# A change to a kernel

A Trainium2 kernel in Tile. Each change is traced through the code before it is run; then its result is given, and at the end why.

## The inputs

From the reference program:

~~~python
D_MODEL = 1024
BATCH = 1
SEQ = 1024
DEPTH = 1
DEC_BATCH = 1
DEC_SEQ = 32
PAST_LEN = 512
CHUNK = 64
Q_BLOCK = 128
EPS = 1e-6
GLA_HEADS = 4
GLA_DK = D_MODEL // 2 // GLA_HEADS
GLA_DV = D_MODEL // GLA_HEADS
GLA_KEY = GLA_HEADS * GLA_DK
GLA_VAL = GLA_HEADS * GLA_DV
GLA_RANK = 16
GLA_TAU = 16.0
DIFF_HEADS = 8
DIFF_HD = D_MODEL // (2 * DIFF_HEADS)
DIFF_VD = 2 * DIFF_HD
DIFF_QK = DIFF_HEADS * 2 * DIFF_HD
DIFF_VAL = DIFF_HEADS * DIFF_VD
ROT_DIM = DIFF_HD // 4
ROPE_THETA = 500000.0
IN_SIZES = (GLA_KEY, GLA_KEY, GLA_VAL, GLA_RANK, GLA_VAL,
            DIFF_QK, DIFF_QK, DIFF_VAL, DIFF_VAL,
            D_MODEL, D_MODEL)
IN_TOTAL = sum(IN_SIZES)
IN_SPLITS = tuple(int(s) for s in np.cumsum(IN_SIZES)[:-1])
kernel_name = 'hybrid_gla_diffattn_stream_step'
F32 = jnp.float32
_drawn_inputs = setup_inputs
def setup_inputs(seed: int = 0) -> dict:
    key = jax.random.key(seed)
    ks = jax.random.split(key, 20)
    n = jax.random.normal
    return {
        'x_prompt': n(ks[0], (BATCH, SEQ, D_MODEL), F32),
        'x_sample': n(ks[1], (DEC_BATCH, DEC_SEQ, D_MODEL), F32),
        'cache_diff_k': n(ks[2], (DEPTH, DEC_BATCH, PAST_LEN, DIFF_HEADS, DIFF_VD), F32),
        'cache_diff_v': n(ks[3], (DEPTH, DEC_BATCH, PAST_LEN, DIFF_HEADS, DIFF_VD), F32),
        'state_gla': n(ks[4], (DEPTH, DEC_BATCH, GLA_HEADS, GLA_DK, GLA_DV), F32),
        'pre_norm_g': 1.0 + 0.05 * n(ks[5], (DEPTH, D_MODEL), F32),
        'w_in': n(ks[6], (DEPTH, D_MODEL, IN_TOTAL), F32) * D_MODEL ** -0.5,
        'gla_w_a2': n(ks[7], (DEPTH, GLA_RANK, GLA_KEY), F32) * GLA_RANK ** -0.5,
        'gla_b_a': 0.1 * n(ks[8], (DEPTH, GLA_KEY), F32),
        'gla_norm_g': 1.0 + 0.05 * n(ks[9], (DEPTH, GLA_DV), F32),
        'diff_lambda_q1': 0.1 * n(ks[10], (DEPTH, DIFF_HD), F32),
        'diff_lambda_k1': 0.1 * n(ks[11], (DEPTH, DIFF_HD), F32),
        'diff_lambda_q2': 0.1 * n(ks[12], (DEPTH, DIFF_HD), F32),
        'diff_lambda_k2': 0.1 * n(ks[13], (DEPTH, DIFF_HD), F32),
        'diff_subln_g': 1.0 + 0.05 * n(ks[14], (DEPTH, DIFF_VD), F32),
        'w_proj_gla': n(ks[15], (DEPTH, GLA_VAL, D_MODEL), F32) * GLA_VAL ** -0.5,
        'w_proj_diff': n(ks[16], (DEPTH, DIFF_VAL, D_MODEL), F32) * DIFF_VAL ** -0.5,
        'w_out': n(ks[17], (DEPTH, D_MODEL, D_MODEL), F32) * D_MODEL ** -0.5,
        'post_norm_g': 1.0 + 0.05 * n(ks[18], (DEPTH, D_MODEL), F32),
    }
def setup_inputs(seed=0):
    import zlib
    import numpy as np
    out = dict(_drawn_inputs(seed))
    spreads = {}
    factors = {}
    for name, (base, spread) in spreads.items():
        noise = np.random.default_rng([zlib.crc32(name.encode()), seed]).standard_normal(out[name].shape)
        drawn = base * np.exp(spread * noise) if base else spread * noise
        out[name] = __import__('jax').numpy.asarray(drawn.astype(out[name].dtype))
    for name, factor in factors.items():
        out[name] = (out[name] * factor).astype(out[name].dtype)
    return out
~~~

## The kernel

This version passes the check below. Parts that the changes do not touch are left out, as marked.

~~~python
import math
from contextlib import ExitStack, nullcontext
import numpy as np
import concourse.bass as bass
import concourse.tile as tile
from concourse import mybir
from concourse._compat import with_exitstack
from concourse.masks import make_identity
F32 = mybir.dt.float32
F32R = mybir.dt.float32r
I32 = mybir.dt.int32
AF = mybir.ActivationFunctionType
# ... lines 13 to 16 left out
P = 128
NP = 1024
NS = 32
T = NP + NS
D = 1024
KT = D // P
PAST = 512
GH, GDV = 4, 256
DH, HD = 8, 64
NQ = NP // P
EPS = 1e-6
WC = 352
CHUNKS = [(c * WC, WC) for c in range(T // WC)]
TAU = 16.0
GATE_LIM = 60.0
LAM_INIT = 0.8 - 0.6 * math.exp(0.0)
LEVELS = [64, 32, 16, 8, 4, 2, 1]
# ... lines 34 to 48 stand in the diff
        self.t = 0.0
        self.at = {}
        self.banks = {k: [0.0] * n for k, n in banks.items()}
        self.held = []
    def mark(self, event):
        self.at[event] = self.t
    def free(self, tag, latency):
        self.held.remove(tag)
        self.banks[tag].append(self.t + latency)
    def divide(self, banks):
        assert not self.held
        self.banks = {k: [self.t] * n for k, n in banks.items()}
    def _ready(self, step):
        _, needs, banks = step
        r = max([self.at.get(e, math.inf) + lat for e, lat in needs], default=0.0)
# ... lines 64 to 68 left out
    def run(self, heads, until=lambda: False):
# ... lines 70 to 72 left out
        while not until():
# ... lines 74 to 77 left out
            pick = next((i for i, r in enumerate(ready) if r <= self.t), None)
# ... lines 79 to 82 left out
            cost, _, banks = heads[pick][1]
# ... lines 84 to 93 left out
def hybrid_step_kernel(ctx: ExitStack, tc: tile.TileContext, a):
    nc = tc.nc
    mm = nc.tensor.matmul
    act = nc.scalar.activation
    ve = nc.vector
    dma = nc.sync.dma_start
    st = nc.sync.dma_start
    def pool(name, bufs=1, **kw):
        return tc.alloc_tile_pool(name=name, bufs=bufs, **kw)
    dram = ctx.enter_context(tc.tile_pool(name="dram", bufs=1, space=DRAM))
    cst = ctx.enter_context(tc.tile_pool(name="cst", bufs=1))
# ... lines 105 to 118 left out
    def dbank(name):
        return bank_of("s", name)
    def tbank(name):
        return bank_of("t", name)
    def obank(name):
        return bank_of("o", name)
    divide(BANKS)
    ident = cst.tile([P, P], F32, name="ident")
    make_identity(nc, ident)
    eps = cst.tile([P, 1], F32, name="eps")
    ve.memset(eps, EPS)
    mhalf = cst.tile([P, 4], F32, name="mhalf")
    nc.gpsimd.memset(mhalf, -0.5)
    def rsqrt_mean(s, w, n, cnt):
        ve.tensor_scalar(s[0:w, 0:n], s[0:w, 0:n], 1.0 / cnt, EPS, op0=ALU.mult, op1=ALU.add)
# ... lines 134 to 143 stand in the diff
    ygd = dram.tile([KT, P, T], F32, name="ygd")
    ydd = dram.tile([KT, P, T], F32, name="ydd")
    thd = dram.tile([2, KT, P, T], F32, name="thd")
    ptd = dram.tile([KT, P, T], F32, name="ptd")
    msd = dram.tile([DH, NP], F32, name="msd")
    rsd = dram.tile([DH, NP], F32, name="rsd")
    def x_pair(name):
        return [xp.tile([P, n, 2, T], F32R, tag=f"x{n}", name=f"{name}{n}") for n in (6, 2)]
    X = x_pair("X")
    xs = [X[k // 6][:, k % 6] for k in range(KT)]
    wp = pool("wp", bufs=2)
    v1 = pool("v1")
    ssx = v1.tile([P, NQ + 1], F32, name="ssx")
    xrs = {}
    def norm_square(i):
        t0 = i * P
        w = P if i < NQ else NS
        xn = v1.tile([P, D], F32, tag="xn", bufs=2, name="xn")
        dma(xn[0:w], a["xn"][t0 : t0 + w, :])
        xr = v1.tile([P, KT, P], F32, tag="xr", bufs=2, name="xr")
        dma(xr[:, :, 0:w], a["xT"][i] if i < NQ else a["xTs"])
        if i == 0:
            dma(vecs, a["vecs"])
        s = ssx[0:w, i : i + 1]
        act(xn[0:w], xn[0:w], AF.Square, accum_out=s)
        rsqrt_mean(ssx[:, i : i + 1], w, 1, D)
        xrs[i] = xr
    def norm_scale(i):
        w = P if i < NQ else NS
        ps = tbank("ps_n")
        mm(ps[:, 0:w], ssx[0:w, i : i + 1].to_broadcast([w, P]), ident[0:w, 0:w], start=True, stop=True)
        return xrs[i], ps, i * P, w
    def norm_apply(xr, ps, t0, w, g):
        lo, n = (0, 6) if g == 0 else (6, 2)
        for k in range(lo, lo + n):
            ve.scalar_tensor_tensor(xr[:, k, 0:w], xr[:, k, 0:w], g_pre[:, k : k + 1], ps[:, 0:w],
                                    op0=ALU.mult, op1=ALU.mult)
        act(X[g][:, :, 0, t0 : t0 + w], xr[:, lo : lo + n, 0:w], AF.Copy)
    def norm_low(xr, ps, t0, w, g):
        lo, n = (0, 6) if g == 0 else (6, 2)
        ve.tensor_tensor(X[g][:, :, 1, t0 : t0 + w], xr[:, lo : lo + n, 0:w], X[g][:, :, 0, t0 : t0 + w].bitcast(F32),
                         op=ALU.subtract)
    def norm_tile(i):
        s = norm_scale(i)
        for step in (norm_apply, norm_low):
# ... lines 189 to 195 stand in the diff
    def sample_mm(ps, pair, wh, wl):
        mm(ps[0:64], pair[:, 0, :], wh[:, 0, :], start=True, stop=False)
        for k in range(KT):
# ... lines 199 to 206 stand in the diff
    def sample_tiled(ps, x, w):
        for k in range(KT):
            r = k % 4 * NS
            mm(ps[r : r + NS], x[:, k, :], w[:, k, :], start=k < 4, stop=k >= 4, tile_position=(0, r))
    def sample_sum(dst, ps):
        act(dst, ps[32:64], AF.Copy)
        for r in (0, 64, 96):
            ve.tensor_tensor(dst, ps[r : r + NS], dst, op=ALU.add)
    wrs = {}
    def value_weights(u):
        wr = wrs[u] = v1.tile([P, KT, 512], F32, tag="wr", name="wr")
        wh = v1.tile([P, KT, 512], F32R, tag="wh", bufs=2, name="wh")
        wl = v1.tile([P, KT, 512], F32R, tag="wl", bufs=2, name="wl")
        for k in range(0, KT, 2):
            k2 = slice(k, k + 2)
            dma(wr[:, k2], a["wv"][u, :, k2])
            yield wh, wl
            act(wh[:, k2], wr[:, k2], AF.Copy)
            yield wh, wl
            ve.tensor_tensor(wl[:, k2], wr[:, k2], wh[:, k2].bitcast(F32), op=ALU.subtract)
            yield wh, wl
    def value_tile(u, i, ps):
        t0 = i * P
        dst = (gvd if u < 2 else a["newv"])[:, (u % 2) * 512 : (u % 2) * 512 + 512]
        vo = v1.tile([P, 512], F32, tag="vo", bufs=2, name="vo")
        if i < NQ:
            act(vo, ps, AF.Copy)
            st(dst[t0 : t0 + P, :], vo)
        else:
            if u:
                sample_sum(vo[0:32], ps)
            else:
                act(vo[0:32], ps[32:64], AF.Copy)
                ve.tensor_tensor(vo[0:32], ps[0:32], vo[0:32], op=ALU.add)
            st(dst[NP:T, :], vo[0:32])
    def value_mm(i, wh, wl, meanwhile=lambda: None):
        ps = bank("ps_v")
# ... lines 244 to 290 left out
    with tc.manual_schedule(engines={E.PE, E.Activation, E.DVE, E.Pool}):
# ... lines 292 to 314 left out
        ps = bank("ps_v")
        def first(p, ks):
            for k in ks:
                mm(ps, xs[k][:, p == 1, 0:P], wv[p == 2][:, k, :], start=(p == k == 0), stop=(p == 2 and k == KT - 1))
        first(0, range(6))
        first(1, range(6))
# ... lines 321 to 324 left out
        for p, ks in ((0, (6, 7)), (1, (6, 7)), (2, range(8))):
            first(p, ks)
# ... lines 327 to 330 left out
        nxt = weights(1)
        for i in range(1, NQ + 1):
            value_tile(0, i - 1, ps)
            if i == NQ:
                xsm = sample_pair(xs, "xsm")
            def meanwhile():
                norm_tile(i + 1)
                if i < NQ - 1:
                    norm_square(i + 2)
                if i in (3, 4, 5, 6):
# ... lines 341 to 355 stand in the diff
        le = cst.tile([P, 2], F32, name="le")
        act(le, ls, AF.Exp)
        neglam = cst.tile([P, 1], F32, name="neglam")
        ve.tensor_tensor(neglam, le[:, 1:2], le[:, 0:1], op=ALU.subtract)
        ve.tensor_scalar(neglam, neglam, LAM_INIT, None, op0=ALU.subtract)
        coef = cst.tile([P, 1], F32, name="coef")
        ve.memset(coef, 1.0)
        for r in (32, 96):
            ve.tensor_copy(coef[r : r + 32], neglam[r : r + 32])
        wv = nxt
    for u in range(1, 4):
        ps = bank("ps_v")
        sample_tiled(ps, xsw, wrs[u])
        value_tile(u, NQ, ps)
        nxt = list(value_weights(u + 1))[-1] if u < 3 else None
        for i in range(NQ):
# ... lines 372 to 375 left out
    v1.release()
    tp = pool("tp", side="right", reuse_waits="tile")
    divide(BANKS_GLA)
    S = Order({tag: n for tag, (n, _) in BANKS_GLA.items()})
    def odd(pl, k, n, **kw):
        return pl.tile([P, k * n + 32], F32R, **kw)[:, 16 : 16 + k * n].rearrange("p (k n) -> p k n", k=k)
    def wtile(b):
        wr = wp.tile([P, KT, P], F32, tag="wr", bufs=1, name="wr")
        dma(wr, a["w128"][b])
        wh = odd(wp, KT, P, tag="wh", name="wh")
        act(wh, wr, AF.Copy)
        wl = odd(wp, KT, P, tag="wl", name="wl")
        nc.gpsimd.tensor_tensor(wl, wr, wh.bitcast(F32), op=ALU.subtract)
        return wh, wl
    def proj(w, src, evac):
        wh, wl = w
        for t0, n in CHUNKS:
            ps = bank("ps_w")
            for k in range(KT):
                mm(ps[:, :n], wh[:, k, :], src[k][:, 0, t0 : t0 + n], start=(k == 0), stop=False)
                mm(ps[:, :n], wl[:, k, :], src[k][:, 0, t0 : t0 + n], start=False, stop=False)
                mm(ps[:, :n], wh[:, k, :], src[k][:, 1, t0 : t0 + n], start=False, stop=(k == KT - 1))
            evac(ps[:, :n], slice(t0, t0 + n))
    def fill(jobs, src):
        w = wtile(jobs[0][0])
        for ji, (b, event, begin, needs) in enumerate(jobs):
            wh, wl = w
            evac = done = None
            for t0, n in CHUNKS:
                ps = None
                for k in range(KT):
                    if k % N["fill"] == 0:
                        yield 0.45 * N["fill"], (needs if ps is None else []), (["pj"] if ps is None else [])
                        if evac is None:
                            if ji + 1 < len(jobs):
                                w = wtile(jobs[ji + 1][0])
                            evac, done = begin()
                        if ps is None:
                            ps = bank("ps_w")
                    mm(ps[:, :n], wh[:, k, :], src[k][:, 0, t0 : t0 + n], start=(k == 0), stop=False)
                    mm(ps[:, :n], wl[:, k, :], src[k][:, 0, t0 : t0 + n], start=False, stop=False)
                    mm(ps[:, :n], wh[:, k, :], src[k][:, 1, t0 : t0 + n], start=False, stop=(k == KT - 1))
                with tc.high_priority(offset=N["evac"]):
                    evac(ps[:, :n], slice(t0, t0 + n))
                S.free("pj", W["w_pj"])
            done()
            S.mark(event)
    def silu_into(dst):
        def evac(ps, sl):
            act(dst[:, sl], ps, AF.Tanh, scale=0.5)
            ve.scalar_tensor_tensor(dst[:, sl], dst[:, sl], 1.0, ps, op0=ALU.add, op1=ALU.mult)
        return evac
    def gate_job(b, w, j):
        def begin():
            th = rp.tile([P, T], F32, tag="gate", name="gate")
            return (lambda ps, sl: act(th[:, sl], ps, AF.Tanh, scale=0.5)), (lambda: st(thd[w, j], th))
        return b, ("gate", w, j), begin, []
# ... lines 433 to 438 stand in the diff
            store[h] = gp.tile([P, T], F32, tag=name, name=name)
            return (lambda ps, sl: act(store[h][:, sl], ps, AF.Copy, scale=scale)), (lambda: None)
        return b, (name, h), begin, needs
    def gla_silu_job(h, e):
        def begin():
            gsg[h, e] = tp.tile([P, T], F32, tag=f"sg{e}", name="sg")
            return silu_into(gsg[h, e]), (lambda: None)
        return BLK_GG + 2 * h + e, ("sg", h, e), begin, [(("gla", h - 1), 0.0)] if h else []
    def gla_prep(h):
        b = tp.tile([P, T], F32, tag="b", name="b")
        t1 = gp.tile([P, T], F32, tag="t1", name="t1")
        t2 = gp.tile([P, T], F32, tag="t2", name="t2")
        for t0, n in CHUNKS:
            yield 0.15, [], ["s"]
            sl = slice(t0, t0 + n)
            ps = dbank("ps_z")
# ... lines 455 to 457 left out
            S.free("s", W["z_s"])
        S.mark(("z", h))
        act(t1, t1, AF.Exp, scale=-1.0)
        act(t1, t1, AF.Ln, bias=1.0)
        ve.tensor_tensor(t2, t2, t1, op=ALU.subtract)
        for c0 in range(0, T, P):
            n = min(P, T - c0)
            ve.tensor_tensor_scan(b[:, c0 : c0 + n], ones[:, :n], t2[:, c0 : c0 + n], 0.0, op0=ALU.mult, op1=ALU.add)
        fm = gp.tile([P, 1], F32, tag="fm", name="fm")
        ve.tensor_reduce(fm, b, axis=AX.X, op=ALU.min)
        yield 0.1, [(("z", h), W["z"])], ["t"]
        pf = tbank("pf")
        nc.tensor.transpose(pf[0:1, 0:P], fm, ident)
        f1 = gp.tile([1, 1], F32, tag="f1", name="f1")
        ve.tensor_reduce(f1, pf[0:1, 0:P], axis=AX.X, op=ALU.min)
        fl = gp.tile([1, 1], I32, tag="fl", name="fl")
        ve.tensor_scalar(fl, f1, -TAU * GATE_LIM, None, op0=ALU.is_lt)
        S.free("t", W["pf_t"])
        act(t1, b, AF.Exp, scale=1.0 / TAU)
        ve.tensor_scalar(t2, b, -TAU * GATE_LIM, None, op0=ALU.max)
        act(t2, t2, AF.Exp, scale=-1.0 / TAU)
        yield 0.05, [(("q", h), W["gq"]), (("k", h), W["gk"])], []
        q, k = gq[h], gk[h]
        qh = gp.tile([P, T], F32R, tag="qh", bufs=2, name="qh")
        ql = gp.tile([P, T], F32R, tag="ql", bufs=2, name="ql")
        kh = gp.tile([P, T], F32R, tag="kh", name="kh")
        kl = gp.tile([P, T], F32R, tag="kl", name="kl")
        ve.tensor_tensor(t1, q, t1, op=ALU.mult)
        act(qh, t1, AF.Copy)
        ve.tensor_tensor(ql, t1, qh.bitcast(F32), op=ALU.subtract)
        ve.tensor_tensor(t2, k, t2, op=ALU.mult)
        act(kh, t2, AF.Copy)
        ve.tensor_tensor(kl, t2, kh.bitcast(F32), op=ALU.subtract)
# ... lines 491 to 506 left out
        ps = tbank("ps_as")
# ... lines 508 to 514 left out
    def gla_exact(h):
        q, k, b, qh, ql, ar, fl = gst8[h]
        en = mybir.EngineType
        pv = nc.gpsimd
        flag = nc.values_load(fl[0:1, 0:1], engines=[en.PE, en.Activation, en.Pool, en.SP], min_val=0, max_val=1)
        with tc.If(flag > 0):
            for li, half in enumerate(LEVELS + [0]):
                mask = gp.tile([P, P], F32, tag="sm", name="mask")
                dma(mask, a["masks"][li])
                if half:
# ... lines 525 to 530 left out
                    for dst, i0, i1, src in ((e1, bv, ref, q), (e2, ref, bv, k)):
                        dv = dst[:, :ncol].rearrange("p (c s) -> p c s", s=blk)
# ... lines 533 to 553 left out
    def gla_head(h):
        q, k, b, qh, ql, ar, fl = gst8[h]
        ah = gp.tile([P, 9, P], F32R, tag="ah", name="ah")
        al = gp.tile([P, 9, P], F32R, tag="al", name="al")
# ... lines 558 to 567 left out
        act(b, b, AF.Exp, scale=1.0 / TAU)
        ve.tensor_tensor(k, k, b, op=ALU.mult)
# ... lines 570 to 572 left out
        for c0, n, w in ((8, 1, NS), (0, 4, P), (4, 4, P)):
# ... lines 574 to 577 left out
            pv = ps[0:w, 0 : n * P].rearrange("p (c s) -> p c s", s=P)
# ... lines 579 to 583 left out
        def load_v(pr):
            n, w = (2, P) if pr < 4 else (1, NS)
            vr = tp.tile([P, 2, GDV], F32, tag="vr", name="vr")
            vh = gp.tile([P, 2, GDV], F32R, tag="vh", bufs=2, name="vh")
            vl = gp.tile([P, 2, GDV], F32R, tag="vl", bufs=2, name="vl")
            dma(vr[0:w, 0:n, :], gvd[pr * 2 * P : pr * 2 * P + n * w, h * GDV : (h + 1) * GDV]
                .rearrange("(c p) e -> p c e", p=w))
            act(vh[0:w, 0:n], vr[0:w, 0:n], AF.Copy)
            nc.gpsimd.tensor_tensor(vl[0:w, 0:n], vr[0:w, 0:n], vh[0:w, 0:n].bitcast(F32), op=ALU.subtract)
            S.mark(("v", h, pr))
            vq[pr] = vh, vl
        load_v(4)
        for grp in (2, 0, 1):
# ... lines 597 to 610 left out
            for c in cs:
# ... lines 612 to 616 left out
                vh, vl = vq[c // 2]
                vh, vl = vh[0:w, c % 2, :], vl[0:w, c % 2, :]
# ... lines 619 to 638 left out
                po = obank("po")
# ... lines 640 to 655 left out
            for e in range(2):
# ... lines 657 to 665 left out
                st(ygd[h * 2 + e, :, tsl], yt[:, : n * w])
        S.mark(("gla", h))
    gates = [(BLK_MB + j, 1, j) for j in range(KT)] + [(BLK_MA + j, 0, j) for j in range(KT)]
    first = lambda: tc.high_priority(offset=N["first"])
    PE = {mybir.EngineType.PE}
    def prep_thread():
        for h in range(GH):
            if h:
                yield 0.0, [(("kd", h - 1), 0.0)], []
            yield from gla_prep(h)
            yield 0.4, [(("a", h), W["a"])], []
            gla_exact(h)
            S.mark(("if", h))
    def gla_thread():
        for h in range(GH):
            yield 0.0, [(("if", h), 0.0)], []
            yield from gla_head(h)
    jobs = []
    for h in range(GH + 1):
        if h:
            jobs += [gla_silu_job(h - 1, 0), gla_silu_job(h - 1, 1)]
        if h < GH:
            jobs += [gla_job(BLK_GQ + h, h, gq, "q", float(P ** -0.5), [(("if", h - 1), 0.0)] if h else []),
                     gla_job(BLK_GK + h, h, gk, "k", 1.0, [(("kt", h - 1, 4), 0.0)] if h else [])]
        jobs += [gate_job(*gates.pop(0)) for _ in range(GATES_GLA[h])]
    with tc.manual_schedule(engines=PE):
        left = S.run([[gla_thread(), None, first], [prep_thread(), None, nullcontext],
                      [fill(jobs, xs), None, nullcontext]],
                     until=lambda: ("on", GH - 1, 1) in S.at and jobs[-1][1] in S.at)
    gp.release()
    divide(BANKS)
    S.divide({tag: n for tag, (n, _) in BANKS.items()})
    dp = pool("dp", reuse_waits="tile")
    ct = dp.tile([P, T], F32, name="ct")
    dma(ct, a["ropec"])
    stb = dp.tile([P, T], F32, name="stb")
# ... lines 702 to 710 stand in the diff
    smp = tp.tile([P, 32, NS], F32, tag="b", name="smp")
    pT = smp[:, 0:10, :].rearrange("p (c h) t -> p c h t", h=2)
    vsm = smp[:, 10:18, :].rearrange("p (h a) t -> p h (a t)", h=2)
    ys = smp[:, 18:20, :].rearrange("p a t -> p (a t)")
    def sam(n, h):
        return smp[:, 20 + 4 * n + h % 4, :]
    dqs, dks, dsg = {}, {}, {}
    def parts(n, cnt):
        return [slice(i * n // cnt, (i + 1) * n // cnt) for i in range(cnt)]
    SC = HD ** -0.5
    def rot_job(b, event, needs, split):
        def begin():
            r = dp.tile([P, T], F32, tag="rr", name="rr")
            def done():
                for m in range(2):
                    o = m * HD
                    dma(sw[o : o + 8], r[o + 8 : o + 16])
                    dma(sw[o + 8 : o + 16], r[o : o + 8])
                nc.gpsimd.tensor_tensor(sw, sw, stb, op=ALU.mult)
                for c in parts(T, N["rr"]):
                    ve.tensor_tensor(r[:, c], r[:, c], ct[:, c], op=ALU.mult)
                for c in parts(T, N["rr"]):
                    ve.tensor_tensor(r[:, c], r[:, c], sw[:, c], op=ALU.add)
# ... lines 734 to 814 stand in the diff
        ve.scalar_tensor_tensor(pt[0][:, 0:w], pt[0][:, 0:w], sm[:, 0:1], pt[1][:, 0:w], op0=ALU.mult, op1=ALU.add)
# ... lines 816 to 822 stand in the diff
            att = {}
            yield 0.0, [(("dq", h), 0.0), (("dk", h), 0.0)], []
            yield from diff_scores(h, 0, att)
            if fin is not None:
                yield from fin
            vr = tp.tile([P, NQ, P], F32, tag="sg1", name="vr")
            dma(vr, a["newv"][0:NP, h * P : h * P + P].rearrange("(c p) e -> p c e", p=P))
            vh = odd(dp, NQ, P, tag="vh", name="vh")
            vl = odd(dp, NQ, P, tag="vl", name="vl")
            act(vh, vr, AF.Copy)
            nc.gpsimd.tensor_tensor(vl, vr, vh.bitcast(F32), op=ALU.subtract)
            S.mark(("dv", h))
            osb = tp.tile([P, NP], F32, tag="o", name="osb")
            sqo = rp.tile([P, NP], F32, tag="gst", name="sqo")
            for i in range(NQ):
                g = i // 2
                if i + 1 < NQ:
                    yield from diff_scores(h, i + 1, att)
                p, lat = att.pop(i)
                if i % 2 == 0:
                    ah = dp.tile([P, NQ, 256], F32R, tag="ah", name="ah")
                    al = dp.tile([P, NQ, 256], F32R, tag="al", name="al")
                dsl = slice((i % 2) * P, (i % 2) * P + P)
                for j0 in range(0, i + 1, 4):
                    nj = min(4, i + 1 - j0)
                    yield 0.11 * nj, [(("p", h, i), lat)], ["t"]
                    ps = tbank("ps_t")
                    for j in range(j0, j0 + nj):
                        nc.tensor.transpose(ps[:, (j - j0) * P : (j - j0 + 1) * P], p[:, j * P : j * P + P], ident)
                    pv = ps[:, : nj * P].rearrange("p (c s) -> p c s", s=P)
                    act(ah[:, j0 : j0 + nj, dsl], pv, AF.Copy)
                    ve.tensor_tensor(al[:, j0 : j0 + nj, dsl], pv, ah[:, j0 : j0 + nj, dsl].bitcast(F32),
                                     op=ALU.subtract)
                    S.free("t", W["tr_t"])
# ... lines 857 to 874 stand in the diff
        def ctile(h, shape, name):
            return (tp, rp)[h % 2].tile(shape, F32, tag=("vr", "a2s")[h % 2], name=name)
        def load_k(h):
            kc = ctile(h, [P, PAST], "kc")
            dma(kc, a["cachek"][h])
            S.mark(("kc", h))
            return kc
        def load_v(h):
            vcs = ctile(h, [P, 4, P], "vcs")
            dma(vcs, a["cachev"][:, h * P : h * P + P].rearrange("(c p) e -> p c e", p=P))
            dma(vsm[0:NS, h % 2], a["newv"][NP:T, h * P : h * P + P])
            S.mark(("sv", h))
            return vcs
# ... lines 888 to 908 stand in the diff
            sm = tp.tile([P, 1], F32, tag="sm", name="sm")
            act(p, ps[:, 0:w], AF.Exp, bias=nm, accum_out=sm)
            S.free("s", W["ss_s"])
            r1 = tp.tile([P, 1], F32, tag="r1", name="r1")
            ve.reciprocal(r1, sm)
            ve.tensor_tensor(r1, r1, coef, op=ALU.mult)
            ve.tensor_scalar(p, p, r1, None, op0=ALU.mult)
            S.mark(("sp", h0))
            for c0, n, kw in ((0, 4, P), (4, 1, NS)):
                yield 0.11 * n, [(("sp", h0), W["sp"])], ["t"]
                pt = tbank("ps_st")
                for c in range(c0, c0 + n):
                    nc.tensor.transpose(pt[0:kw, (c - c0) * P : (c - c0 + 1) * P], p[:, c * P : c * P + kw], ident)
                pv = pt[0:kw, 0 : n * P].rearrange("p (c h m t) -> p c h m t", h=2, m=2, t=NS)
                act(pT[0:kw, c0 : c0 + n], pv[:, :, :, 0, :], AF.Copy)
                ve.tensor_tensor(pT[0:kw, c0 : c0 + n], pv[:, :, :, 1, :], pT[0:kw, c0 : c0 + n], op=ALU.add)
# ... lines 925 to 939 stand in the diff
            ve.tensor_scalar(os_, os_, ss, None, op0=ALU.mult)
            S.mark(("so", h0))
            yield 0.1, [(("so", h0), W["so"])], ["t"]
            pt = tbank("ps_so")
            nc.tensor.transpose(pt[:, 0:64], os_, ident[0:64, 0:64])
            for h in hs:
                y = ys[:, (h - h0) * NS : (h - h0 + 1) * NS]
                ve.scalar_tensor_tensor(y, pt[:, (h - h0) * NS : (h - h0 + 1) * NS], gs_half, sgs[h],
                                        op0=ALU.mult, op1=ALU.mult)
                st(ydd[h, :, NP:T], y)
            S.free("t", W["so_t"])
    jobs = []
    for h in range(-1, DH):
        need = [(("qk", h - 1), 0.0)] if h >= 1 else []
        n = GATES_DIFF[h + 1]
        if h + 1 < DH:
            jobs.append(rot_job(BLK_DQ + h + 1, ("dq", h + 1), need, split_q(h + 1)))
# ... lines 957 to 964 stand in the diff
                             [fill(jobs, xs), None, nullcontext]],
                     until=lambda: ("pv", DH - 1, 3) in S.at and jobs[-1][1] in S.at)
    dp.release()
    yp = pool("yp", reuse_waits="tile")
    ytiles = [yp.tile([P, 2, T], F32R, tag=f"y{k}", name=f"y{k}") for k in range(KT)]
    lp_ = pool("ldp", reuse_waits="tile")
    def ld(name):
        return lp_.tile([P, T], F32, tag="ld", bufs=3, name=name)
    def load_split(src, dst, stage, scale=lambda k, r: None):
        for k in range(KT):
            r = stage(k)
            dma(r, src[k])
            scale(k, r)
            y = dst[k]
            act(y[:, 0, :], r, AF.Copy)
            ve.tensor_tensor(y[:, 1, :], r, y[:, 0, :].bitcast(F32), op=ALU.subtract)
    load_split(ygd, ytiles, lambda k: ld("ygr"))
    tha = {}
    def load_tha(j):
        if j < KT:
            tha[j] = ld("tha")
            dma(tha[j], thd[0, j])
    def pg_evac(j):
        def evac(ps, sl):
            ve.scalar_tensor_tensor(tha[j][:, sl], tha[j][:, sl], 1.0, ps, op0=ALU.add, op1=ALU.mult)
        return evac
    def pg_first():
# ... lines 992 to 995 left out
        for j, k in sorted(((j, k) for j in range(2) for k in range(KT)), key=lambda e: (e[1] + N["lead"] * e[0], e[0])):
            yield 1.36, [(("qk", DH - 1), W["yg0"] + W["yg"] * k)], [] if b else ["pj", "pj", "s", "s"]
            if not b:
                d = [dbank("ps_w") for _ in range(2)]
# ... lines 1000 to 1014 left out
        yield from fill([pg_job(j) for j in range(2, KT)], ytiles)
    def pg_job(j):
        def begin():
            def done():
                st(ptd[j], tha[j])
                load_tha(j + 2)
            return pg_evac(j), done
        return BLK_PG + j, ("pg", j), begin, []
    with tc.manual_schedule(engines=PE):
        S.run(left + [[pg_first(), None, nullcontext]])
    tp.release()
# ... lines 1026 to 1028 left out
    dma(gpost, a["gpost"].to_broadcast([P, D]))
# ... lines 1030 to 1032 left out
    dma(rs, msd)
    act(rs, rs, AF.Ln, bias=eps[0:DH])
    act(rs, rs, AF.Exp, scale=-0.5)
    st(rsd, rs)
    rsb = {}
    def scale(k, r):
        if k % 2 == 0:
            rsb[0] = cp.tile([P, 2, NP], F32, tag="cwh", name="rsb")
            dma(rsb[0], rsd[k : k + 2, :].unsqueeze(0).to_broadcast([P, 2, NP]))
        ve.tensor_tensor(r[:, 0:NP], r[:, 0:NP], rsb[0][:, k % 2], op=ALU.mult)
    load_split(ydd, yd, lambda k: cp.tile([P, T], F32, tag=("cwr", "cwl")[k % 2], name="ydr"), scale)
    mg = []
    for j in range(KT):
        th = ld("thb")
        dma(th, thd[1, j])
        pt = ld("ptl")
        dma(pt, ptd[j])
        y = yp.tile([P, 2, T], F32R, tag=f"y{j}", name=f"m{j}")
        def evac(ps, sl, th=th, pt=pt, y=y):
            ve.scalar_tensor_tensor(th[:, sl], th[:, sl], 1.0, ps, op0=ALU.add, op1=ALU.mult)
            ve.tensor_tensor(pt[:, sl], pt[:, sl], th[:, sl], op=ALU.add)
            act(y[:, 0, sl], pt[:, sl], AF.Copy, scale=0.5)
# ... lines 1055 to 1061 stand in the diff
        wr = cp.tile([P, KT, 256], F32, tag="cwr", name="cwr")
        dma(wr, a["wout"][u])
        if u == 0:
            wh = cp.tile([P, KT, 256], F32R, tag="cwh", name="cwh")
            wl = cp.tile([P, KT, 256], F32R, tag="cwl", name="cwl")
        else:
            wh, wl = (C[:, n, 16 : 16 + KT * 256].rearrange("p (k n) -> p k n", k=KT) for n in (2 * u - 2, 2 * u - 1))
        for k in range(0, KT, 2):
            k2 = slice(k, k + 2)
            act(wh[:, k2], wr[:, k2], AF.Copy)
            ve.tensor_tensor(wl[:, k2], wr[:, k2], wh[:, k2].bitcast(F32), op=ALU.subtract)
# ... lines 1073 to 1078 stand in the diff
    ogw = [wp.tile([P, D], F32, tag=t, name=f"ogw{t}{n}") for t in ("wh", "wl") for n in range(2)]
    og += ogw
    ssq = op.tile([P, 9, 4], F32, name="ssq")
    for u in range(4):
        wh, wl = cw[u]
        csl = slice(u * 256, u * 256 + 256)
        raw = cp.tile([P, KT, 256], F32, tag="cwr", name="raw")
        dma(raw, a["wout"][u])
        for i in range(NQ + 1):
            t0 = i * P
            w = P if i < NQ else NS
            ps = (bank, dbank)[i % 2]("ps_c")[:, 0:256]
            if i < NQ:
                for k in range(KT):
                    mm(ps, mg[k][:, 0, t0 : t0 + P], wh[:, k, :], start=(k == 0), stop=False)
                    mm(ps, mg[k][:, 1, t0 : t0 + P], wh[:, k, :], start=False, stop=False)
                    mm(ps, mg[k][:, 0, t0 : t0 + P], wl[:, k, :], start=False, stop=(k == KT - 1))
                src = ps
            else:
                sample_tiled(ps, mgs, raw)
                tl = op.tile([NS, 256], F32, tag="tl", name="tl")
                sample_sum(tl, ps)
                src = tl
            sqj = op.tile([P, 256], F32, tag="sqj", name="sqj")
            act(sqj[0:w], src[0:w], AF.Square, accum_out=ssq[0:w, i, u : u + 1])
            ve.tensor_tensor(og[i][0:w, csl], src[0:w], gpost[0:w, csl], op=ALU.mult)
            if u == 3:
                xn = op.tile([P, D], F32, tag="xn", bufs=3, name="xn")
                dma(xn[0:w], a["xn"][t0 : t0 + w, :])
# ... lines 1108 to 1110 left out
                for half in (slice(0, 512), slice(512, D)):
                    ve.scalar_tensor_tensor(og[i][0:w, half], og[i][0:w, half], s1[0:w], xn[0:w, half],
                                            op0=ALU.mult, op1=ALU.add)
# ... lines 1114 to 1119 left out
_IN_OFF = np.cumsum([0, 512, 512, 1024, 16, 1024, 1024, 1024, 1024, 1024, 1024, 1024])
# ... lines 1121 to 1123 left out
def _shape_constants():
# ... lines 1125 to 1138 left out
    for h in LEVELS:
        same = (i[:, None] // (2 * h)) == (i[None, :] // (2 * h))
        first = (i[:, None] % (2 * h)) < h
# ... lines 1142 to 1145 left out
def kernel(**inputs):
# ... lines 1147 to 1151 left out
    gq, gk, gv, gr, gg, dq, dk, dv, dg, ma, mb = [w[:, _IN_OFF[i] : _IN_OFF[i + 1]] for i in range(11)]
# ... lines 1153 to 1189 left out
~~~

## The check

Each version is built for the chip and then run in the instruction-level simulator with its race detector on. The run must end, and the outputs must be finite and agree with the reference within bounds. A version can fail by a data race, a semaphore race, a deadlock, NaN or inf, wrong values, a read of memory that it has not written, or a refusal by the build. The simulator fills memory that was never written with NaN and refuses most reads of bytes that still belong to an earlier tile. Tile gives a tile its slot at its first write; tiles of one tag take their slots in the order in which the code first writes them, while other ready work may be reordered; a deadlock over slots is found when the kernel is built.

## Change 1, to the kernel above

~~~diff
--- before.py
+++ after.py
@@ -34,15 +34,15 @@
 BLK_GQ, BLK_GK, BLK_GG, BLK_DQ, BLK_DK, BLK_DG, BLK_MA, BLK_MB = 0, 4, 8, 16, 24, 32, 40, 48
 BLK_PG, BLK_PD = 56, 64
 GATES_GLA = [0, 1, 1, 1, 1]
-GATES_DIFF = [2, 1, 1, 1, 1, 1, 1, 2, 2]
-N = {"fin": 1, "rr": 3, "q": 2, "k": 4, "fill": 2, "first": 200, "evac": 1200, "lead": 2}
+GATES_DIFF = [1, 1, 1, 1, 1, 1, 1, 2, 3]
+N = {"rr": 3, "split": 2, "fill": 2, "first": 200, "evac": 1200, "lead": 2}
 W = {
     "w_pj": 1.5, "z_s": 6.02, "z": 15.1, "a": 0.07, "pf_t": 0.58, "gk": 0.6, "gq": 4.35, "qk": 8.01,
     "a_t": 1.14, "as_t": 0.79, "kd": 3.96, "kt_t": 0.3, "kt": 8.05, "v": 3.97, "s_s": 0.37, "st": 1.91,
     "po_o": 0.67, "sg": 0.65, "on": 6.76, "y_t": 0.64, "pv": 1.41, "m_o": 1.54, "dq": 7.76, "dk": 14.32,
-    "tr_t": 2.27, "dv": 5.65, "at": 2.45, "pv_o": 1.1, "sdg": 1.84, "sdk": 21.35, "kc": 7.45, "ss_s": 3.69,
+    "tr_t": 2.27, "dv": 5.65, "at": 2.45, "pv_o": 1.6, "sdg": 1.84, "sdk": 21.35, "kc": 7.45, "ss_s": 3.69,
     "sp": 7.1, "st_t": 1.14, "sv": 3.44, "spt": 0.43, "so_o": 3.58, "so": 4.1, "so_t": 0.72, "yg0": 4.48,
-    "yg": 1.18, "pg_b": 1.72, "sm": 1.98, "sm_w": 0.00141, "sm_s": 2.25, "p": 2.4, "p_w": 0.00204,
+    "yg": 1.18, "pg_b": 1.72, "p": 4.2, "p_w": 0.0042, "s_s0": 1.5, "s_w0": 0.0024, "s_s1": 0.3, "s_w1": 0.0012, "dg": 2.5,
 }
 class Order:
     def __init__(self, banks):
@@ -134,10 +134,6 @@
         nc.gpsimd.tensor_tensor(s[0:w, 0:n], s[0:w, 0:n], mhalf[0:w, 0:n], op=ALU.pow)
     one_h = cst.tile([P, P], F32, name="one_h")
     ve.memset(one_h, 1.0 / P)
-    causal = cst.tile([P, P], F32, name="causal")
-    ve.memset(causal, 1.0)
-    nc.gpsimd.affine_select(causal, causal, pattern=[[1, P]], compare_op=ALU.is_ge, fill=0.0,
-                            base=0, channel_multiplier=-1)
     vecs = cst.tile([P, 40], F32, name="vecs")
     g_pre, b_gate, g_gla, g_sub = vecs[:, 0:8], vecs[:, 8:12], vecs[:, 12:14], vecs[:, 14:15]
     gvd = dram.tile([T, D], F32, name="gvd")
@@ -189,7 +185,7 @@
             for g in range(2):
                 step(*s, g)
     def sample_pair(src, name):
-        t = cst.tile([P, KT, 2 * NS], F32R, tag="pair", name=name)
+        t = v1.tile([P, KT, 2 * NS], F32R, tag="pair", name=name)
         for k in range(KT):
             nc.gpsimd.tensor_copy(t[:, k, :].rearrange("p (s n) -> p s n", s=2), src[k][:, :, NP:T].bitcast(F32))
         return t
@@ -199,8 +195,8 @@
             mm(ps[0:32], pair[:, k, 0:NS], wl[:, k, :], start=False, stop=False)
         for k in range(1, KT):
             mm(ps[0:64], pair[:, k, :], wh[:, k, :], start=False, stop=(k == KT - 1))
-    def sample_whole(src, name):
-        t = cst.tile([P, 2, KT, NS], F32, tag="pair", name=name)[:, 0]
+    def sample_whole(src, pl, name):
+        t = pl.tile([P, 2, KT, NS], F32, tag="pair", name=name)[:, 0]
         for k in range(KT):
             nc.gpsimd.tensor_tensor(t[:, k], *(src[k][:, n, NP:T].bitcast(F32) for n in range(2)), op=ALU.add)
         return t
@@ -341,15 +337,15 @@
                     weights(3 if i < 6 else 2)
             ps = value_mm(i, *wv, meanwhile)
         value_tile(0, NQ, ps)
-        xsw = sample_whole(xs, "xsw")
+        xsw = sample_whole(xs, v1, "xsw")
         wgs = gate_weights()
         gg_half = cst.tile([P, 2], F32, name="gg_half")
         ve.tensor_scalar(gg_half, g_gla, 0.5, None, op0=ALU.mult)
         gs_half = cst.tile([P, 1], F32, name="gs_half")
         ve.tensor_scalar(gs_half, g_sub, 0.5 * (1.0 - LAM_INIT), None, op0=ALU.mult)
-        lv = cst.tile([P, 4, HD], F32, name="lv")
+        lv = v1.tile([P, 4, HD], F32, name="lv")
         dma(lv, a["lamv"].unsqueeze(0).to_broadcast([P, 4, HD]))
-        lp = cst.tile([P, 2, HD], F32, name="lp")
+        lp = v1.tile([P, 2, HD], F32, name="lp")
         ve.tensor_tensor(lp, lv[:, 0:2, :], lv[:, 2:4, :], op=ALU.mult)
         ls = cst.tile([P, 2], F32, name="ls")
         ve.tensor_reduce(ls, lp, axis=AX.X, op=ALU.add)
@@ -433,6 +429,10 @@
     gp = pool("gp", reuse_waits="tile")
     ones = gp.tile([P, P], F32, name="ones")
     ve.memset(ones, 1.0)
+    causal = gp.tile([P, P], F32, name="causal")
+    ve.memset(causal, 1.0)
+    nc.gpsimd.affine_select(causal, causal, pattern=[[1, P]], compare_op=ALU.is_ge, fill=0.0,
+                            base=0, channel_multiplier=-1)
     gq, gk, gsg, gst8 = {}, {}, {}, {}
     def gla_job(b, h, store, name, scale, needs):
         def begin():
@@ -702,9 +702,8 @@
     dma(stb, a["ropes"])
     sw = dp.tile([P, T], F32, name="sw")
     nc.gpsimd.memset(sw, 0.0)
-    for n, dt, tags in ((T, F32, ("rr",)), (NP, F32R, ("q00", "q10")), (NP, F32, ("p0", "p0", "p1")),
-                        (NP + 32, F32R, ("vh", "vl")), (NQ * 256, F32R, ("ah", "al")),
-                        (NP, F32R, ("k0", "k1", "kl0", "kl1", "q01", "q11"))):
+    for n, dt, tags in ((T, F32, ("rr", "sg")), (NP, F32R, ("qh0", "ql0", "kh0", "kl0", "qh1", "ql1", "kh1", "kl1")),
+                        (NP, F32, ("p0", "p0", "p1")), (NP + 32, F32R, ("vh", "vl")), (NQ * 256, F32R, ("ah", "al"))):
         for tag in tags:
             dp.tile([P, n], dt, tag=tag, bufs=tags.count(tag), name="first")
     qsam, ksam, sgs = {}, {}, {}
@@ -734,81 +733,65 @@
                 split(r)
             return (lambda ps, sl: act(r[:, sl], ps, AF.Copy)), done
         return b, event, begin, needs
+    def split(h, r, tag, scale):
+        hi = dp.tile([P, NP], F32R, tag=f"{tag}h{h % 2}", name=f"{tag}h")
+        lo = dp.tile([P, NP], F32R, tag=f"{tag}l{h % 2}", name=f"{tag}l")
+        for c in parts(NP, N["split"]):
+            act(hi[:, c], r[:, c], AF.Copy, scale=scale)
+            ve.scalar_tensor_tensor(lo[:, c], r[:, c], scale, hi[:, c].bitcast(F32), op0=ALU.mult, op1=ALU.subtract)
+        return hi, lo
     def split_q(h):
         def f(r):
-            q0 = dp.tile([P, NP], F32R, tag=f"q0{h % 2}", name="q0")
-            q1 = dp.tile([P, NP], F32R, tag=f"q1{h % 2}", name="q1")
-            for c in parts(NP, N["q"]):
-                act(q0[0:64, c], r[0:64, c], AF.Copy, scale=SC)
-                act(q1[64:128, c], r[64:128, c], AF.Copy, scale=SC)
-                ve.scalar_tensor_tensor(q0[64:128, c], r[0:64, c], SC, q0[0:64, c].bitcast(F32),
-                                        op0=ALU.mult, op1=ALU.subtract)
-                ve.scalar_tensor_tensor(q1[0:64, c], r[64:128, c], SC, q1[64:128, c].bitcast(F32),
-                                        op0=ALU.mult, op1=ALU.subtract)
+            dqs[h] = split(h, r, "q", SC)
             qsam[h] = sam(0, h)
             act(qsam[h], r[:, NP:T], AF.Copy, scale=SC)
-            dqs[h] = q0, q1
         return f
     def split_k(h):
         def f(r):
             st(a["newk"][h], r)
-            k0 = dp.tile([P, NP], F32R, tag="k0", name="k0")
-            k1 = dp.tile([P, NP], F32R, tag="k1", name="k1")
-            kl0 = dp.tile([P, NP], F32R, tag="kl0", name="kl0")
-            kl1 = dp.tile([P, NP], F32R, tag="kl1", name="kl1")
-            for c in parts(NP, N["k"]):
-                act(k0[0:64, c], r[0:64, c], AF.Copy)
-                act(k1[64:128, c], r[64:128, c], AF.Copy)
-                ve.tensor_tensor(kl0[0:64, c], r[0:64, c], k0[0:64, c].bitcast(F32), op=ALU.subtract)
-                ve.tensor_tensor(kl1[64:128, c], r[64:128, c], k1[64:128, c].bitcast(F32), op=ALU.subtract)
-            for t, src, dst in ((k0, 0, 64), (k1, 64, 0), (kl0, 0, 64), (kl1, 64, 0)):
-                dma(t[dst : dst + 64].bitcast(F32), t[src : src + 64].bitcast(F32))
+            dks[h] = split(h, r, "k", 1.0)
             ksam[h] = sam(1, h)
             act(ksam[h], r[:, NP:T], AF.Copy)
-            dks[h] = (k0, k1), (kl0, kl1)
         return f
     def dgate_job(h):
         def begin():
-            dsg[h] = tp.tile([P, T], F32, tag="sg0", name="sg")
+            dsg[h] = tp.tile([P, T], F32, tag="sg0", name="sg") if h % 2 else dp.tile([P, T], F32, tag="sg", name="sg")
             def done():
                 sgs[h] = sam(2, h)
                 nc.gpsimd.tensor_copy(sgs[h], dsg[h][:, NP:T])
             return silu_into(dsg[h]), done
-        return BLK_DG + h, ("dg", h), begin, [(("fin", h - 1), 0.0)] if h else []
-    def diff_fin(h, osb, sqo):
-        for n0 in (0, 512):
-            yield 0.86, [(("pv", h, 3), W["pv"])], ["o"]
-            ps = obank("ps_m")
-            mm(ps, one_h, sqo[:, n0 : n0 + 512], start=True, stop=True)
-            act(sqo[0:1, n0 : n0 + 512], ps[0:1], AF.Copy)
-            S.free("o", W["m_o"])
-        st(msd[h : h + 1, :], sqo[0:1, :])
-        yield 0.0, [(("dg", h), 0.0)], []
-        for c in parts(NP, N["fin"]):
-            ve.scalar_tensor_tensor(osb[:, c], osb[:, c], gs_half, dsg[h][:, c], op0=ALU.mult, op1=ALU.mult)
-        st(ydd[h, :, 0:NP], osb)
-        S.mark(("fin", h))
+        return BLK_DG + h, ("dg", h), begin, [(("pv", h - 2, 3), 0.0)] if h >= 2 else []
+    def diff_mean(h, sqo):
+        yield 0.5, [(("pv", h, 3), W["pv"])], ["o"]
+        ps = obank("ps_m")[:, 0:256]
+        for n in range(4):
+            mm(ps[32 * n : 32 * n + 32], one_h[:, 0:32], sqo[:, n * 256 : n * 256 + 256], start=True, stop=True,
+               tile_position=(0, 32 * n))
+        act(sqo[:, 0:256], ps, AF.Copy)
+        S.free("o", W["m_o"])
+        st(msd[h].rearrange("(n t) -> n t", n=4), sqo[0:P:32, 0:256])
     def diff_scores(h, i, out):
         w = (i + 1) * P
         qsl = slice(i * P, i * P + P)
-        qs, (ks, kls) = dqs[h], dks[h]
+        (qh, ql), (kh, kl) = dqs[h], dks[h]
         sm = dp.tile([P, 2], F32, tag="sm", bufs=2, name="sm")
         pt = []
-        soft = W["sm"] + w * W["sm_w"]
-        for m in range(2):
-            cost = sum(max(0.11, min(512, w - n0) / 2200) for n0 in range(0, w, 512)) * 2
-            yield cost, [(("dk", h), W["dk"]), (("dq", h), W["dq"])], ["s"]
-            ps = dbank("ps_s")
-            for n0 in range(0, w, 512):
-                n = min(512, w - n0)
-                mm(ps[:, n0 : n0 + n], qs[m][:, qsl], ks[m][:, n0 : n0 + n], start=True, stop=False)
-                mm(ps[:, n0 : n0 + n], qs[m][:, qsl], kls[m][:, n0 : n0 + n], start=False, stop=True)
+        chunks = [slice(n0, min(n0 + 512, w)) for n0 in range(0, w, 512)]
+        cost = 0.2 + sum(max(0.33, 3 * (c.stop - c.start) / 2200) for c in chunks)
+        yield cost, [(("dk", h), W["dk"]), (("dq", h), W["dq"])], ["s", "s"]
+        pss = [dbank("ps_s") for _ in range(2)]
+        for c in chunks:
+            for n, (x, y) in enumerate(((qh, kh), (qh, kl), (ql, kh))):
+                for m in range(2):
+                    r = slice(m * HD, m * HD + HD)
+                    mm(pss[m][:, c], x[r, qsl], y[r, c], start=(n == 0), stop=(n == 2), tile_position=(m * HD, 0))
+        for m, ps in enumerate(pss):
             ve.memset(ps[0:64, w - 64 : w], -1e30)
             nm = dp.tile([P, 1], F32, tag=f"nm{m}", bufs=2, name="nm")
             ve.tensor_reduce(nm, ps[:, 0:w], axis=AX.X, op=ALU.max, negate=True)
             p = dp.tile([P, NP], F32, tag=f"p{m}", bufs=2 - m, name="p")
             act(p[:, 0:w], ps[:, 0:w], AF.Exp, bias=nm, accum_out=sm[:, m : m + 1])
-            S.free("s", soft + W["sm_s"])
+            S.free("s", W["s_s0"] + m * W["s_s1"] + w * (W["s_w0"] + m * W["s_w1"]))
             pt.append(p)
         ve.reciprocal(sm, sm)
         ve.tensor_scalar(pt[1][:, 0:w], pt[1][:, 0:w], sm[:, 1:2], neglam, op0=ALU.mult, op1=ALU.mult)
@@ -816,7 +799,7 @@
         S.mark(("p", h, i))
         if i == NQ - 1:
             S.mark(("qk", h))
-        out[i] = pt[0], soft + W["p"] + w * W["p_w"]
+        out[i] = pt[0], W["p"] + w * W["p_w"]
     def diff_main():
         fin = None
         for h in range(DH):
@@ -857,18 +840,20 @@
                 S.mark(("at", h, i))
                 if i % 2 == 0:
                     continue
-                yield 0.32 * (i + 0.5), [(("at", h, i), W["at"]), (("dv", h), W["dv"])], ["o"]
+                yield 0.32 * (i + 0.5), [(("at", h, i), W["at"]), (("dv", h), W["dv"]), (("dg", h), W["dg"])], ["o"]
                 po = obank("po")[:, 0:256]
                 for j in range(i + 1):
                     cs = slice(0, 256) if j < i else slice(P, 256)
                     mm(po[:, cs], vh[:, j, :], ah[:, j, cs], start=(j == 0), stop=False)
                     mm(po[:, cs], vh[:, j, :], al[:, j, cs], start=False, stop=False)
                     mm(po[:, cs], vl[:, j, :], ah[:, j, cs], start=False, stop=(j == i))
-                act(sqo[:, g * 256 : g * 256 + 256], po, AF.Square)
-                act(osb[:, g * 256 : g * 256 + 256], po, AF.Copy)
+                gsl = slice(g * 256, g * 256 + 256)
+                act(sqo[:, gsl], po, AF.Square)
+                ve.scalar_tensor_tensor(osb[:, gsl], po, gs_half, dsg[h][:, gsl], op0=ALU.mult, op1=ALU.mult)
                 S.free("o", W["pv_o"])
                 S.mark(("pv", h, g))
-            fin = diff_fin(h, osb, sqo)
+            st(ydd[h, :, 0:NP], osb)
+            fin = diff_mean(h, sqo)
         yield from fin
     def sample_thread():
         w = PAST + NS
@@ -888,21 +873,17 @@
         for h0 in range(0, DH, 2):
             hs = (h0, h0 + 1)
             kcs = [load_k(h) for h in hs]
-            vcs = []
-            for h, kc in zip(hs, kcs):
-                if h == h0:
-                    yield 0.6, [(("dk", h0 + 1), W["sdk"]), (("dg", h0 + 1), W["sdg"]), (("kc", h), W["kc"])], ["s"]
-                    ps = dbank("ps_ss")
-                else:
-                    yield 0.6, [(("kc", h), W["kc"])], []
-                for m in range(2):
-                    r0 = ((h - h0) * 2 + m) * 32
-                    hr = slice(m * HD, m * HD + HD)
-                    mm(ps[r0 : r0 + 32, 0:PAST], qsam[h][hr, :], kc[hr, :], start=True, stop=True,
-                       tile_position=(m * HD, r0))
-                    mm(ps[r0 : r0 + 32, PAST:w], qsam[h][hr, :], ksam[h][hr, :], start=True, stop=True,
-                       tile_position=(m * HD, r0))
-                vcs.append(load_v(h))
+            yield 1.1, [(("dk", h0 + 1), W["sdk"]), (("dg", h0 + 1), W["sdg"])] + [(("kc", h), W["kc"]) for h in hs], ["s"]
+            ps = dbank("ps_ss")
+            for cached in (True, False):
+                for h, kc in zip(hs, kcs):
+                    for m in range(2):
+                        r0 = ((h - h0) * 2 + m) * 32
+                        hr = slice(m * HD, m * HD + HD)
+                        k, c = (kc, slice(0, PAST)) if cached else (ksam[h], slice(PAST, w))
+                        mm(ps[r0 : r0 + 32, c], qsam[h][hr, :], k[hr, :], start=True, stop=True,
+                           tile_position=(m * HD, r0))
+            vcs = [load_v(h) for h in hs]
             nm = tp.tile([P, 1], F32, tag="nm", name="nm")
             ve.tensor_reduce(nm, ps[:, 0:w], axis=AX.X, op=ALU.max, negate=True)
             p = tp.tile([P, w], F32, tag="yt", name="p")
@@ -925,15 +906,15 @@
                 S.free("t", W["st_t"])
             S.mark(("spt", h0))
             os_ = tp.tile([64, P], F32, tag="yt", name="os_")
-            for h in hs:
-                yield 0.6, [(("spt", h0), W["spt"]), (("sv", h), W["sv"])], ["o"]
-                r = slice((h - h0) * 32, (h - h0) * 32 + 32)
-                o = obank("po_s")[r, 0:P]
-                for c in range(4):
-                    mm(o, pT[:, c, h - h0, :], vcs[h - h0][:, c, :], start=(c == 0), stop=False, tile_position=(0, r.start))
-                mm(o, pT[0:NS, 4, h - h0, :], vsm[0:NS, h - h0], start=False, stop=True, tile_position=(0, r.start))
-                act(os_[r], o, AF.Copy)
-                S.free("o", W["so_o"])
+            yield 0.8, [(("spt", h0), W["spt"])] + [(("sv", h), W["sv"]) for h in hs], ["o"]
+            o = obank("po_s")[:, 0:P]
+            for c in range(5):
+                for n in range(2):
+                    kw, v = (P, vcs[n][:, c, :]) if c < 4 else (NS, vsm[0:NS, n])
+                    mm(o[32 * n : 32 * n + 32], pT[0:kw, c, n, :], v, start=(c == 0), stop=(c == 4),
+                       tile_position=(0, 32 * n))
+            act(os_, o[0:64], AF.Copy)
+            S.free("o", W["so_o"])
             ss = tp.tile([64, 1], F32, tag="ss", name="ss")
             act(vsm[0:64, 0], os_, AF.Square, accum_out=ss)
             rsqrt_mean(ss, 64, 1, P)
@@ -957,8 +938,7 @@
         jobs += [gate_job(*gates.pop(0)) for _ in range(min(n, 1))]
         if h + 1 < DH:
             jobs.append(rot_job(BLK_DK + h + 1, ("dk", h + 1), need, split_k(h + 1)))
-        if h >= 0:
-            jobs.append(dgate_job(h))
+            jobs.append(dgate_job(h + 1))
         jobs += [gate_job(*gates.pop(0)) for _ in range(n - 1)]
     with tc.manual_schedule(engines=PE):
         left = S.run(left + [[diff_main(), None, first], [sample_thread(), None, nullcontext],
@@ -1055,7 +1035,6 @@
             ve.scalar_tensor_tensor(y[:, 1, sl], pt[:, sl], 0.5, y[:, 0, sl].bitcast(F32), op0=ALU.mult, op1=ALU.subtract)
         proj(wtile(BLK_PD + j), yd, evac)
         mg.append(y)
-    mgs = sample_whole(mg, "mgs")
     C = xp.tile([P, 6, 2 * T], F32R, tag="x6", name="C")
     cw = []
     for u in range(4):
@@ -1073,6 +1052,7 @@
         cw.append((wh, wl))
     lp_.release()
     op = pool("op", reuse_waits="tile")
+    mgs = sample_whole(mg, op, "mgs")
     oga = xp.tile([P, 4, D], F32, tag="x2", name="oga")
     og = [oga[:, n] for n in range(4)]
     og += [op.tile([P, D], F32, name=f"ogb{n}") for n in range(1)]
~~~

### Trace

1. The hunks in order.
   - `GATES_DIFF`, `N` and `W` change: some keys go, and `split`, `s_s0`, `s_w0`, `s_s1`, `s_w1` and `dg` arrive.
   - `causal` moves from `cst` to `gp`.
   - `sample_pair` and `sample_whole` move tag `pair` to `v1` or `op`, and `lv`/`lp` move to `v1`.
   - The `dp` tag list gains `sg` and renames the q/k tags.
   - q and k get full high/low splits, with no copies between partition halves.
   - The gates alternate between `tp` `sg0` and `dp` `sg`.
   - `diff_fin` becomes `diff_mean`, with four column tiles.
   - `diff_scores` takes two `s` banks and uses row tiles.
   - The gate product moves into the PV evacuation.
   - Sample scores and sample PV are regrouped.
   - `dgate_job(h + 1)` is issued one head earlier, and `mgs` is made after `op` opens.

2. Constants. GLA gates are 0+1+1+1+1 = 4. Diff gates are 1+6·1+2+3 = 12. The list holds 16, so every `gates.pop(0)` is served. At h=7, n=3: one pop, then two, and the last job is still a gate. The removed keys `fin`, `q`, `k`, `sm`, `sm_w` and `sm_s` were read only in replaced lines.

3. Moved small tiles. `xsm` then `xsw` share one `pair` slot of 8·64·4 = 2048 B in `v1`. `xsw` is last used in `sample_tiled(ps, xsw, wrs[u])`, before `v1.release()`. `lv` and `lp` end at `tensor_reduce(ls, lp)`. `mgs` is written from `mg` in `yp` before the u loop reads it. `causal` is written in `gp` before the GLA threads start. Its reads are in left-out lines, and the printed diff phase never names it after `gp.release()`.

4. Space. `v1` gains 2048+1024+512 = 3584 B while `cst` loses 512+2048+1536 = 4096 B. In the diff phase `dp` gains one [P, T] tile, 4224 B; the eight q/k tags match the old eight at 4096 B each. Net growth is 4224−4096 = 128 B. The visible `dp` tiles are 5·4224+8·4096+3·4096+2·4224+2·8192 = 91008 B. With x 67584 B and `wp` 20992 B that is 179584 B, before `tp`, `rp` and `cst`, whose tiles are partly left out. The total cannot be formed. 128 B is small, but this phase looks nearly full, so some doubt stays.

5. Splits. For h=0, `hi` is `qh0` and `lo` is `ql0`; each half of 512 columns is written on all 128 partitions. Act writes F32R, then DVE writes r·SC − hi. `dks[0]` has the same form with scale 1.0. Head 2 reuses `qh0`, and Tile passes that slot on only after head 0's last read. Head 7 reuses head 5 in the same way. Both DVE inputs start at partition 0, so the quadrant hazard does not arise. The removed DMAs took the upper/lower copies with them, and no reader of those copies remains.

6. Does `diff_scores` still compute the same product? For m=0, `r` is 0:64 and for m=1 it is 64:128, and the tile positions (0,0) and (64,0) match the operands' start partitions. The terms are qh·kh, qh·kl and ql·kh; only lo·lo is dropped. At i=0, w=128: one chunk, three matmuls per m. At i=4, w=640: chunks 0:512 and 512:640. At i=7: two chunks of 512. Each chunk lies in one bank, with `start` only at n=0, so no group clears another's bits.

7. Could the two row tiles meet in a bank? The Trainium skill's PSUM page says two TensorE writes from different row tiles of one tiling mode into one bank × quadrant collide. Here `pss` holds two separate tiles, and live tiles never share a bank, so m=0 and m=1 write apart. All accumulation in a bank comes from one row tile. The next tile in that bank waits for the Exp and max readers of the last. DVE's memset on `pss[0]` touches other banks than m=1's matmuls. F32R uses all 128 output columns, so no column tiling is asked of it.

8. The bank model. `yield cost, ..., ["s", "s"]` takes two, `dbank` is called twice, and the m loop frees twice. `pg_first` asks for two `s` as well, so two exist. The sample thread frees its `s` before its next yield, hence no hold-and-wait.

9. Gate jobs. dg(0) and dg(1) have no needs; dg(2) needs ("pv", 0, 3). Main at head h needs dg(h), which follows dk(h) in `jobs`. pv(h−2,3) is marked before main reaches head h. dq(h) needs qk(h−2), earlier still. No cycle is found. Slot `sg` passes 0→2→4→6, and dg(2)'s `begin` runs only after head 0's last reader is traced; `sg0` passes 1→3→5→7. dg(7) waits on pv(5,3).

10. The sooner gate could overwrite a live `sgs`: sam(2, 4) is sam(2, 0). dg(4) comes after pv(2,3). The sample stage for heads 0 and 1 is ready at dk(1) and dg(1) and ranks above `fill`, so about two heads lie between. `qsam[4]` already overwrites `qsam[0]` at an earlier point, although the last `sgs` read lies later in its stage than the `qsam` read. The margin is a schedule matter, yet wide.

11. PV evacuation. `scalar_tensor_tensor(osb[:, gsl], po, gs_half, dsg[h][:, gsl])` has one PSUM tensor, one SBUF tensor and a pointer scalar, which is legal. g=0 covers 0:256 and g=3 covers 768:1024, so `osb` is whole before `st(ydd...)`. `sqo` squares the ungated `po`, as before.

12. `diff_mean`. n=0 writes partitions 0:32 from columns 0:256; n=3 writes 96:128 from 768:1024. Each `start=True` clears its own quadrant. All 128 rows are written before the Copy. The overwrite of `sqo[:, 0:256]` is ordered behind the matmul reads. The store takes partitions 0, 32, 64 and 96 through dim 0 to a 4×256 view of `msd[h]`. Order n·256+t is right. The last mean runs from `left` after `dp.release()`, but touches only `rp`, `cst` and PSUM.

13. Sample scores. (h0,m0), (h0,m1), (h1,m0) and (h1,m1) write quadrants 0, 32, 64 and 96 of the first bank, then of the second for columns 512:544. Neighbouring row tiles share a bank now. Is that a collision? The page cited in step 7 measures it per bank × quadrant, and the quadrants differ. `load_v` now runs after all the score matmuls, so `kc` slots are released by then.

14. Sample PV. Two groups interleave in quadrants 0 and 32, each starting at c=0 and ending at c=4 with K=32. `vsm[0:NS, n]` matches `h % 2`. One Copy takes `o[0:64]`, both halves written. Closed.

15. Forecast. No fault follows from the printed lines. The riskiest new access is the pair of row-tiled F32R score streams; `pss = [dbank("ps_s") for _ in range(2)]` closes it by giving each its own banks. What remains is the 128 B of growth and the unseen builder's view of row-tiled F32R. A pass is expected.

Verdict before the run: it passes the check (chance of passing: 80 in 100).

### Result

The version passed the check. It also gave the right result on a Trainium2 chip.

## Why change 1 passed

A near version produced NaN or inf:

~~~text
NonfiniteError: thd_81 has 135168 nan elements, 100%
~~~

From that version to this one:

~~~diff
--- before.py
+++ after.py
@@ -35,5 +35,5 @@
 BLK_PG, BLK_PD = 56, 64
 GATES_GLA = [0, 1, 1, 1, 1]
-GATES_DIFF = [1, 1, 1, 1, 1, 1, 1, 1, 3]
+GATES_DIFF = [1, 1, 1, 1, 1, 1, 1, 2, 3]
 N = {"rr": 3, "split": 2, "fill": 2, "first": 200, "evac": 1200, "lead": 2}
 W = {
~~~

One easy break is the count of gate jobs. `gates` holds 16 entries: eight with `w` = 1, then eight with `w` = 0. Only `gates.pop(0)` turns an entry into a job, and only that job's `st(thd[w, j], th)` fills its part of `thd`. `GATES_GLA` takes 0+1+1+1+1 = 4. The line that keeps it right is `GATES_DIFF = [1, 1, 1, 1, 1, 1, 1, 2, 3]`, which takes the other 12.

The near version has 1 in place of the 2. Its sum is 11, so 15 jobs run and the last entry, `(BLK_MA + 7, 0, 7)`, is never popped. Nothing writes `thd[0, 7]`, yet `load_tha` still loads it with `dma(tha[j], thd[0, j])`. The message names `thd_81` with 135168 NaN elements. That is 128·1056, exactly one [P, T] block, and 100% fits a block that was never stored. The block is inferred from the counts, since the message gives no index. Too few pops raise no error, because nothing asserts that `gates` is empty.

The deciding rule, that each `thd` block needs one job before it is loaded, comes from the code. That unwritten memory reads as NaN comes from the check's description. The near version on a chip: not run.

The trace in hindsight. The forecast was right. Step 2 holds the count that decides it: 4 + 12 = 16, which the near version misses. Its conclusion, "every `gates.pop(0)` is served", guards only against too many pops. With 15 pops every pop is served too, and the step did not say that a sum below 16 leaves a block of `thd` unwritten.

Three steps have false words. Step 4, "The visible `dp` tiles are": its sum of 91008 B leaves out the small printed tiles `sm` and `nm`, which does not change its conclusion. Step 12, "touches only `rp`, `cst` and PSUM": the last mean also stores to DRAM, `st(msd[h]...)`. Step 13, "Neighbouring row tiles share a bank now": the removed lines already put both `m` row tiles into one `ps`.

The pass settles the space doubt of step 4, and the simulator and chip runs settle the row-tiled F32R doubt of step 15 for this program. Step 4 could not form a total because tiles are left out; step 10 rested on a guess about a wide schedule margin.

To carry over. When a change redistributes work from a list popped by per-stage counts, add the counts up against the list's length and check that every block read later has a popped job that writes it.
